# A change to a kernel

A Trainium2 kernel in raw Bass. Each change is traced through the code before it is run; then its result is given, and at the end why.

## The inputs

From the reference program:

~~~python
D_MODEL = 2048
BATCH = 1
SEQ = 256
DEPTH = 2
N_EVEN = (DEPTH + 1) // 2
N_ODD = DEPTH // 2
N_MEM = 256
ROPE_THETA = 500000.0
ROT_FRAC = 4
EPS = 1e-6
Q_BLOCK = 128
MLA_HEADS = 8
MLA_Q_RANK = 512
MLA_KV_RANK = 256
MLA_NOPE = 128
MLA_ROPE = 64
MLA_V = 128
MOBA_HEADS = 8
MOBA_DH = 128
MOBA_BLOCK = 256
MOBA_TOPK = 3
MOBA_QCHUNK = 32
SWA_HEADS = 16
SWA_KV_HEADS = 2
SWA_DH = 64
SWA_WINDOW = 128
DIL_HEADS = 6
DIL_DH = 128
DIL_PATTERNS = ((128, 1), (512, 4), (2048, 16))
MEM_HEADS = 4
MEM_DH = 128
MEMQ_W = MEM_HEADS * MEM_DH
EVEN_VW = MLA_HEADS * MLA_V + MOBA_HEADS * MOBA_DH + MEMQ_W
EVEN_SPLITS = (MLA_Q_RANK, MLA_KV_RANK, MLA_ROPE, 3 * MOBA_HEADS * MOBA_DH, MEMQ_W, EVEN_VW)
EVEN_IN = sum(EVEN_SPLITS)
ODD_VW = SWA_HEADS * SWA_DH + DIL_HEADS * DIL_DH + MEMQ_W
ODD_SPLITS = ((SWA_HEADS + 2 * SWA_KV_HEADS) * SWA_DH, 3 * DIL_HEADS * DIL_DH, MEMQ_W, ODD_VW)
ODD_IN = sum(ODD_SPLITS)
GRID_W = 64
CTX_LEN = 256
N_MIXERS = 2
N_LRU = (DEPTH + 1) // 2
def setup_inputs(seed=0):
    out = dict(first_inputs(seed))
    for name, value in second_inputs(seed + 1).items():
        if name != "x":
            out[name + "_2"] = value
    return out
def setup_inputs(seed=0):
    import zlib
    import numpy as np
    out = dict(_drawn_inputs(seed))
    spreads = {}
    factors = {'ev_norm_g': 8.0,
     'ev_q_norm_g': 8.0,
     'ev_kv_norm_g': 8.0,
     'ev_mem_norm_g': 8.0,
     'od_norm_g': 8.0,
     'od_sinks': 33.362,
     'od_mem_norm_g': 8.0,
     'final_norm_g': 2.807,
     'lru_conv_b_2': 3.117,
     'lru_gate_b_2': 25.695,
     'att_q_norm_2': 8.0,
     'att_k_norm_2': 8.0,
     'att_lambda_2': 6.981,
     'att_subln_2': 4.822}
    for name, (base, spread) in spreads.items():
        noise = np.random.default_rng([zlib.crc32(name.encode()), seed]).standard_normal(out[name].shape)
        drawn = base * np.exp(spread * noise) if base else spread * noise
        out[name] = __import__('jax').numpy.asarray(drawn.astype(out[name].dtype))
    for name, factor in factors.items():
        out[name] = (out[name] * factor).astype(out[name].dtype)
    return out
~~~

## The kernel

This version passes the check below. Parts that the changes do not touch are left out, as marked.

~~~python
import math
from contextlib import ExitStack
import numpy as np
import concourse.bass as bass
from concourse import mybir
F32 = mybir.dt.float32
F32R = mybir.dt.float32r
ACT = mybir.ActivationFunctionType
ALU = mybir.AluOpType
AX = mybir.AxisListType.X
P = 128
SEQ = 256
D = 2048
KT = D // P
TT = SEQ // P
EPS = 1e-6
NEG = -1e30
MLA_HEADS, MLA_QR, MLA_KVR, NOPE, ROPE, MLA_DV = 8, 512, 256, 128, 64, 128
# ... lines 19 to 22 left out
EV_CKV = MLA_QR
EV_KPE = EV_CKV + MLA_KVR
EV_LAT = EV_KPE + ROPE
# ... lines 26 to 40 left out
OD_IN = OD_GATE + OD_VW
EV_QA = EV_QKV
EV_KVA = EV_QA + MLA_HEADS * (NOPE + ROPE)
ATT_HEADS, ATT_DH = 16, 64
GROUPS = 4
LRU_C = 8.0
LAM_INIT = 0.8 - 0.6 * math.exp(-0.3 * 1)
CHUNK = 512
SLOTS = 8
HIS = 4
UNIT = 2 * CHUNK
# ... lines 52 to 104 left out
    for _name, _, _n in _tile:
# ... lines 106 to 114 left out
    def s_at(self, tt, kt=0):
# ... lines 116 to 145 left out
        for _ in range(places.count(k)):
# ... lines 147 to 161 left out
EV_PRE, OD_PRE = (6, 11), (0, 2)
EV_FILL, OD_FILL = (0, 2, 4, 9, 1, 3, 5, 10, 7), (1, 9, 3, 4, 5, 6, 10, 11, 7)
# ... lines 164 to 208 left out
for _stage, _n in (("od_out", 36), ("lru_in", 64), ("lru_out", 40), ("att_in", 128), ("att_out", 32)):
    _queue([(_stage, u) for u in range(_n)])
POS = {unit: at for at, unit in enumerate(RING)}
assert len(POS) == len(RING)
# ... lines 213 to 219 stand in the diff
    SPLIT_BEFORE.append(sum(_made))
    if _name == "mod":
        LO_BY.append(None)
# ... lines 223 to 226 left out
SPLIT_UNITS = [U for U, by in enumerate(LO_BY) if by is not None]
# ... lines 228 to 239 left out
EVICTED = ([(stage, c) for stage in ("mkv0", "mkv1", "ev_a") for c in range(2)] + [("ev_b", c) for c in EV_PRE + EV_FILL]
# ... lines 241 to 252 left out
LAST_OF = {multiplied(*chunk) - 1: chunk for chunk in EVICTED}
# ... lines 254 to 284 left out
YT = [("ev", p, 4 + j % 4) for j, p in enumerate((8, 9))] + [("ev", p, 2 + p % 2) for p in (4, 5, 6, 7)] + [("ev", p, 6 + p % 2) for p in range(4)] \
    + [("od", p, (0, 4, 5, 2, 4, 5, 2, 4, 5)[p]) for p in range(9)]
YT_AT = {(layer, p): j for j, (layer, p, _) in enumerate(YT)}
# ... lines 288 to 294 stand in the diff
    with ctx:
        def sb(name, shape, dtype=F32, owner=ctx):
            return owner.enter_context(nc.sbuf_tensor(name, shape, dtype))
        def sem(name):
            return ctx.enter_context(nc.semaphore(name))
        PS = ctx.enter_context(nc.psum_tensor("ps", [P, 8, CHUNK], F32))
        X = sb("x_res", [P, TT, D])
# ... lines 302 to 305 left out
        MODT = sb("mod_t", [P, 2, 48, 2])
        BC = sb("bcast", [P, 272])
        ST = sb("stats", [P, 9, 4])
        HS = sb("head_stats", [P, 2, 16])
        SC = sb("scalars", [P, 512])
# ... lines 311 to 326 left out
        BUF = sb("second_block", [P, 17536])
        FTH = sb("features_hi", [P, KT, 2 * SEQ], F32R)
        FTL = sb("features_lo", [P, KT, 2 * SEQ], F32R)
# ... lines 330 to 350 left out
        ident = const("ident")
        SUBG, QG, KG, SINK = BC[:, 0:128], BC[:, 128:192], BC[:, 192:256], BC[:, 256:272]
        MKV = MKVB[:].rearrange("p (l t c) -> p l t c", l=2, t=TT)
        HE = HB[:, 0:TT * EV_W].rearrange("p (t c) -> p t c", c=EV_W)
        HO = HB[:, 0:TT * OD_IN].rearrange("p (t c) -> p t c", c=OD_IN)
        MEMX = MEMB[:].rearrange("p (t d) -> p t d", t=TT)
        GR = GRB[:].rearrange("p (v c) -> p v c", c=P)
        HQ = AR[:, 0:TT * EV_LAT].rearrange("p (t c) -> p t c", c=EV_LAT)
# ... lines 359 to 367 left out
        S = a_s.rearrange("p (a c) -> p a c", a=2)
# ... lines 369 to 371 left out
        NM, LS, RL, ES, SN = (HS[:, :, j:j + 2] for j in (0, 2, 4, 6, 8))
        XN, CN, CX = (BUF[:, j * TT * D:(j + 1) * TT * D].rearrange("p (t d) -> p t d", t=TT) for j in range(3))
        FG = BUF[:, 12288:12288 + D]
        TMP_B = BUF[:, 14336:16384].rearrange("p (j c) -> p j c", j=4)
# ... lines 376 to 390 left out
        MSC = SC[:, 440:504]
        G_LAT, G_CTX, G_ATT = BUF[:, 12288:14336], BUF[:, 14336:16384], BUF[:, 0:D]
# ... lines 393 to 398 left out
        RQK = d_qk.rearrange("p (t c) -> p t c", t=6)
        RV = d_v.rearrange("p (t c) -> p t c", t=4)
        RG = d_g.rearrange("p (t c) -> p t c", t=2)
        DYT = d_y.rearrange("p (k s) -> p k s", s=SEQ)
# ... lines 403 to 405 left out
        OS = d_os.rearrange("p (t c) -> p t c", t=TT)
        DSQ = BUF[:, 13312:16384]
        DT1, DT2 = d_qkt[:, 0:512], d_qkt[:, 512:1024]
        DS48, DS8 = SC[:, 0:48], SC[:, 48:56]
        DYH, DYL = FTH[:, :, 0:SEQ], FTL[:, :, 0:SEQ]
        s_const, s_consta, s_rows, s_mem, s_x, s_bc, s_ctx, s_fg, s_cx2, s_out = map(sem, (
            "const_loaded", "first_const_loaded", "vector_rows_loaded", "mem_loaded", "x_loaded", "bcast_loaded",
            "ctx_loaded", "final_g_loaded", "ctx_loaded_again", "out_stored"))
        s_w = [sem(f"weights_landed{j}") for j in range(SLOTS)]
        s_hi, s_lo, s_lop, s_wused = map(sem, ("weights_hi", "weights_lo_by_vector", "weights_lo_by_gpsimd", "weight_units_used"))
        s_vt, s_vec, s_cond, s_cs = map(sem, ("vectors_transposed", "vectors_ready", "cond_hi", "cond_ready"))
        s_sq, s_sqc, s_ms, s_rt, s_rs = map(sem, ("squares_summed", "chunk_squares_summed", "mean_square", "root_taken", "rstd_ready"))
        s_xn, s_xt, s_tmp, s_xh, s_xl = map(sem, ("rows_normalized", "rows_transposed", "features_scaled", "features_hi", "features_lo"))
        s_gd, s_ge, s_rh, s_re = map(sem, ("chunk_first_tile_done", "chunk_evicted", "residual_gated", "residual_added"))
        s_rope, s_kpe, s_kpt = map(sem, ("rope_done", "kpe_transposed", "kpe_ready"))
        s_kd, s_kdt, s_kts, s_t1, s_qk, s_sc, s_sm, s_mx, s_ex, s_pt, s_pe, s_o, s_rl, s_ys, s_yt, s_yh, s_ye = map(sem, (
# ... lines 422 to 424 left out
        s_sk, s_sk2, s_l2 = map(sem, ("sink_shifted", "sink_max", "sink_added"))
        s_mods, s_modt, s_modd, s_msc = map(sem, ("mod_rows_ready", "mod_summed", "mod_ready", "mod_scale_ready"))
        s_dve = sem("vector_step")
        s_lam, s_exl, s_ltab, s_xg, s_xn0, s_xn1 = map(sem, (
            "lru_decay_ready", "lru_exp_ready", "lru_table_ready", "x_times_final_g", "rows0_chunk_normalized", "rows1_chunk_normalized"))
        SQUARED = np.cumsum([2, 2, 4, 2, 2]).tolist()
        s_gw = [sem(f"gate_weights_landed{b}") for b in range(2)]
        s_cv, s_xc, s_gt, s_sg, s_gs, s_ab, s_w2a, s_w2, s_sqr, s_ix, s_b, s_sn, s_hsum, s_y, s_bv = map(sem, (
            "lru_conv_tap", "lru_conv", "lru_gates", "lru_sigmoids", "lru_silu", "lru_a", "lru_a2", "lru_1ma2", "lru_sqrt",
            "lru_ix", "lru_b", "lru_scan", "lru_sum", "lru_y", "lru_block_vectors"))
        s_yhi, s_ylo = map(sem, ("y_hi", "y_lo"))
        s_dg, s_gb, s_gbe = map(sem, ("gate_diag", "gate_bcast", "gate_bcast_ready"))
        s_dqe, s_dstep, s_tstep, s_pstep, s_dm, s_dp0, s_qn = map(sem, (
            "diff_chunk_evicted", "diff_head_step", "diff_tail_step", "diff_prep_step", "diff_qk_ms", "diff_qk_root", "diff_qk_normal"))
        s_e1, s_e2, s_e3, s_e4, s_e5, s_e8, s_e9, s_e10, s_e11, s_oe = map(sem, (
# ... lines 440 to 452 stand in the diff
        def lo_made(U, i=None, per=0, turns=0):
            pool, before = LO_BY[U]
            return s_lop if pool else s_lo, at(before + 1 - turns * per, i, per)
# ... lines 456 to 458 left out
        def _(sp):
            sp.dma_start(CST[:], consts[:, 0:NCONST_ALL]).then_inc(s_const, 16)
            sp.dma_start(MEMX, t["mem"].rearrange("b (t p) d -> p (b t) d", p=P)).then_inc(s_mem, 16)
            for v, tile in enumerate(VECTORS):
                row = 0
                for name, layer, n in tile:
# ... lines 465 to 468 left out
                    sp.dma_start(GR[row:row + n, v, :], src.rearrange("(r c) -> r c", c=P)).then_inc(s_rows, 16)
                    row += n
            def unit(U, w, k0, nk, col, n, i=None, per=0):
                dst = raw(U, nk * n).rearrange("p (k n) -> p k n", k=nk)
                cols = col if i is None else sp.snap(col)
                if U + per >= SLOTS:
                    sp.wait_ge(*raw_free(U + per - SLOTS, i, per, 1 if per else 0))
                src = w.rearrange("(k p) n -> p k n", p=P)[:, k0:k0 + nk, bass.ds(cols, n)]
                sp.dma_start(dst, src).then_inc(s_w[U % SLOTS], 16)
# ... lines 478 to 483 left out
            def weights(U, stage, u):
# ... lines 485 to 492 left out
                else:
                    name, col = {"mkv0": ("ev_w_mem_kv", 0), "mkv1": ("od_w_mem_kv", 0), "ev_b": ("ev_w_in", EV_LAT), "uq": ("ev_w_uq", 0),
                                 "ukv": ("ev_w_ukv", 0), "ev_out": ("ev_w_out", 0), "od_b": ("od_w_in", 0), "od_out": ("od_w_out", 0)}[stage]
                    unit(U, t[name][0], 2 * j, 2, col + c * CHUNK, CHUNK)
            for U, (stage, u) in enumerate(RING[:FIRST_LOOPED]):
                weights(U, stage, u)
                if U == 3:
                    sp.dma_start(X[:], t["x"].rearrange("b (t p) d -> p (b t) d", p=P)).then_inc(s_x, 16)
                    sp.dma_start(CSTA[:], consts[:, NCONST_ALL:NCONST]).then_inc(s_consta, 16)
            gwv = t["lru_gate_w_2"][0].rearrange("d g n c e -> c d g n e")
            lw = t["lru_w_in_2"][0]
            def lru_units(i):
                loop = i is not None
                for b in range(2):
# ... lines 507 to 511 left out
                    if loop:
                        sp.wait_ge(s_gt, i * 2 + b - 1)
                    else:
                        sp.wait_ge(s_xn, 1)
                    for d in range(2):
                        for g in range(2):
                            sp.dma_start(GW[:, b, d * 2 + g, :], gwv[:, d, g, bass.ds(n, 1), :]).then_inc(s_gw[b], 16)
# ... lines 519 to 522 left out
            for u in range(KT // 2):
                unit(UNIT0["lru_out"] + 32 + u, t["lru_w_out_2"][0], u * 2, 2, 3 * CHUNK, CHUNK)
            def att_units(i=None):
                for j in range(4):
                    for u in range(8):
                        unit(UNIT0["att_in"] + j * 8 + u, t["att_w_in_2"][0], u * 2, 2, j * D if i is None else i * CHUNK + j * D,
                             CHUNK, i, 32)
            att_units()
            with sp.Fori(1, GROUPS) as i:
                att_units(i)
            for j, (c, u) in enumerate(OUT_UNITS[:16]):
                unit(UNIT0["att_out"] + j, t["att_w_out_2"][0], u * 2, 2, c * CHUNK, CHUNK)
            with sp.Fori(2, 4) as i:
                for u in range(8):
# ... lines 537 to 545 stand in the diff
                pe.wait_ge(*lo_made(U, i, per))
            def multiply(U, k0, nk, kt, n, tiles, x, i=None, per=0, hold=None, order=None, tile_done=None):
                split_ready(U, i, per)
                k_first, k_last = order or (0, kt - 1)
                wh, wl = (w.rearrange("p (k n) -> p k n", k=nk) for w in (high(U, nk * n), low(U, nk * n)))
                for m, bank in tiles:
                    if hold is not None and m in hold:
                        pe.wait_ge(*hold[m])
                    for k in range(k0, k0 + nk):
                        xh, xl = x(k, m)
                        for j, (a, w) in enumerate(((xh, wh), (xh, wl), (xl, wh))):
                            mm = pe.matmul(PS[:, bank, 0:n], a, w[:, k - k0, :], start=(k == k_first and j == 0), stop=(k == k_last and j == 2))
                    if tile_done is not None and m == tiles[0][0]:
                        mm.then_inc(tile_done, 1)
                mm.then_inc(s_wused, 1)
# ... lines 561 to 564 left out
            def xt(k, m):
                cols = slice(k * SEQ + m * P, k * SEQ + (m + 1) * P)
                return ATH[:, cols], ATL[:, cols]
            def project(stage, u, x=xt):
# ... lines 569 to 572 left out
                multiply(POS[stage, u], 2 * j, 2, kt, unit_width(stage, u) // 2, tiles, lambda k, m: x(k0 + k, m), hold=hold,
                         tile_done=s_gd if POS[stage, u] in LAST_OF else None)
# ... lines 575 to 586 left out
            def to_features(rows, first=0, count=8, before=None):
                for j in range(first, first + count):
                    q = fills[0]
                    if q >= 4:
                        pe.wait_ge(s_tmp, q - 3)
                    if before is not None:
                        before(j)
                    for k in range(2):
                        for tt in range(TT):
                            col = (k * TT + tt) * P
                            mm = pe.transpose(PS[:, 4 + q % 4, col:col + P], rows(tt, 2 * j + k), ident)
                    mm.then_inc(s_xt, 1)
                    fills[0] += 1
            def tiles_of(rows):
                return lambda tt, k: rows[:, tt, k * P:(k + 1) * P]
            def features_ready(ahead=0):
                pe.wait_ge(s_xl, fills[0] - ahead)
# ... lines 604 to 730 left out
            def mem1(k, m):
                cols = slice(k * SEQ + m * P, k * SEQ + (m + 1) * P)
# ... lines 733 to 922 left out
            product("lru_out", 0, KT, CHUNK, all_tiles(0), lru_y)
# ... lines 924 to 927 left out
            product("lru_out", 1, KT, CHUNK, all_tiles(1), ft)
            pe.wait_ge(s_re, RES0["lru_out"] + 1)
            product("lru_out", 2, KT, CHUNK, all_tiles(2), ft)
            pe.wait_ge(s_re, RES0["lru_out"] + 2)
            product("lru_out", 3, KT, CHUNK, [(2, 2), (3, 3)], ft)
            lat = fills[0]
# ... lines 934 to 943 left out
            def att_unit(i, u):
                part, v = divmod(u, 8)
# ... lines 946 to 959 left out
                else:
                    tiles = [(2, 0), (3, 1)]
                    if v == 0:
                        pe.wait_ge(s_dqe, i * 4 + 6)
                if isinstance(i, int):
                    multiply(UNIT0["att_in"] + 32 * (i + 1) + u, 2 * v, 2, KT, CHUNK, tiles, ft, hold=hold)
                else:
                    multiply(UNIT0["att_in"] + 32 + u, 2 * v, 2, KT, CHUNK, tiles, ft, i, 32, hold)
            def qk_transposes(i, j):
                if j == 0:
                    pe.wait_ge(s_qn, i + 2)
                    wait(s_dye, i + 1)
# ... lines 972 to 978 left out
            def scores(i, s, ahead=0):
                j, tt = divmod(s, 2)
                if s == 0:
                    pe.wait_ge(s_dqe, i * 4 + (4 * ahead + 3))
# ... lines 983 to 990 left out
            def weights_transposes(i, s):
                pe.wait_ge(s_e8, i * 8 + (s + 1))
                if s >= 1:
                    pe.wait_ge(s_e10, i * 8 + s)
# ... lines 995 to 1004 stand in the diff
                                   start=(kt == 0), stop=(kt == 3))
                mm.then_inc(s_e11, 1)
            def y_transposes(i, bank):
                pe.wait_ge(s_oy, i + 1)
                for j in range(4):
                    for tt in range(TT):
                        col = (j % 2 * TT + tt) * P
                        mm = pe.transpose(PS[:, bank + j // 2, col:col + P], OS[:, tt, j * P:(j + 1) * P], ident)
                mm.then_inc(s_dyt, 1)
            def projections_behind(i, heads):
                for u in range(16, 24):
                    att_unit(i, u)
                if heads:
                    pe.wait_ge(s_dqe, i * 4 + 6)
                    y_transposes(i, 2)
# ... lines 1020 to 1024 left out
                    att_unit(i, 28 + j)
                    qk_transposes(i, j)
            for u in range(8):
                if u == 0:
# ... lines 1029 to 1041 stand in the diff
                    if s < 7:
                        scores(i, s + 1)
                    att_unit(i, 2 * s)
                    weights_transposes(i, s)
                    att_unit(i, 2 * s + 1)
                    weights_values(i, s)
                projections_behind(i, True)
            with pe.Fori(0, GROUPS - 2) as i:
                heads_behind(i)
            heads_behind(GROUPS - 2)
            def att_y(k, m):
                return DYH[:, k, m * P:(m + 1) * P], DYL[:, k, m * P:(m + 1) * P]
            def out_unit(j):
# ... lines 1055 to 1079 stand in the diff
                    pe.wait_ge(s_re, RES0["att_out"] + c - 1)
                out_unit(j)
        @block.scalar
        def _(act):
            act.dma_start(SUBG, t["att_subln_2"][0].unsqueeze(0).to_broadcast([P, 128])).then_inc(s_bc, 16)
            act.dma_start(QG, t["att_q_norm_2"][0].unsqueeze(0).to_broadcast([P, 64])).then_inc(s_bc, 16)
            act.dma_start(KG, t["att_k_norm_2"][0].unsqueeze(0).to_broadcast([P, 64])).then_inc(s_bc, 16)
            act.dma_start(LV, t["att_lambda_2"][0].rearrange("a b -> (a b)").unsqueeze(0).to_broadcast([P, 256])).then_inc(s_bc, 16)
            act.dma_start(SINK, t["od_sinks"][0].unsqueeze(0).to_broadcast([P, 16])).then_inc(s_bc, 16)
            def hi(U, n=UNIT, i=None, per=0):
# ... lines 1090 to 1092 left out
                act.copy(high(U, n), raw(U, n)).then_inc(s_hi, 1)
            def his(stage, units, n=UNIT, i=None, per=0):
                for u in units:
                    hi(UNIT0[stage] + u, n, i, per)
# ... lines 1097 to 1102 left out
            def squares(r, rows, junk):
                for j, row in enumerate(rows):
                    if SQUARED[r] - len(rows) + j:
                        act.wait_ge(s_sq, SQUARED[r] - len(rows) + j)
                    act.activation(junk[:, 0:row.shape[-1]], row, ACT.Square, accum_out=ST[:, r, j:j + 1]).then_inc(s_sq, 1)
            sums = [0]
            def chunk_squares(tiles, sums_of, c, junk):
                for tt in range(TT):
                    if sums[0]:
                        act.wait_ge(s_sqc, sums[0])
                    act.activation(junk, tiles[:, tt, c * CHUNK:(c + 1) * CHUNK], ACT.Square, accum_out=sums_of[:, tt, c:c + 1]).then_inc(s_sqc, 1)
# ... lines 1114 to 1118 left out
            def scale_features(scale, shift, tmp, first=0, count=8):
                for j in range(first, first + count):
                    q = fills[0]
                    fills[0] += 1
                    act.wait_ge(s_xt, q + 1)
                    if q >= 4:
                        act.wait_ge(s_xl, q - 3)
                    for k in range(2):
                        ins = act.activation(tmp[:, q % 4, k * SEQ:(k + 1) * SEQ], PS[:, 4 + q % 4, k * SEQ:(k + 1) * SEQ], ACT.Identity,
                                             scale=scale(2 * j + k), bias=0.0 if shift is None else shift(2 * j + k))
                    ins.then_inc(s_tmp, 1)
            def evict(stage, c):
                act.wait_ge(s_gd, EVICTED.index((stage, c)) + 1)
                r, j0, n, silu = {"mkv0": 0, "mkv1": 0, "ev_a": 1, "ev_b": 1, "uq": 2, "ukv": 2, "od_b": 3, "od_c": 3}[stage], 0, CHUNK, False
                cols = slice(c * CHUNK, (c + 1) * CHUNK)
                if stage in ("mkv0", "mkv1"):
                    rows = MKV[:, 0 if stage == "mkv0" else 1]
                elif stage == "ev_a":
                    rows, cols, n = HQ, slice(EV_CKV, EV_LAT) if c else slice(0, MLA_QR), EV_LAT - EV_CKV if c else MLA_QR
                elif stage == "ev_b":
                    rows, silu = HE, c >= EV_GATE // CHUNK
                elif stage == "uq":
                    rows, cols = HE, slice(EV_QA + c * CHUNK, EV_QA + (c + 1) * CHUNK)
                elif stage == "ukv":
                    rows, j0, cols = HE, 2, slice(EV_KVA + c * CHUNK, EV_KVA + (c + 1) * CHUNK)
                elif stage == "od_b":
                    rows, silu = HO, c >= OD_GATE // CHUNK
                else:
                    rows, silu, n, cols = HO, True, OD_IN % CHUNK, slice(OD_IN // CHUNK * CHUNK, OD_IN)
# ... lines 1148 to 1298 left out
            mod_scale = lambda j: (lambda k: MSC[:, 16 * j + k:16 * j + k + 1])
            mod_shift = lambda l, w: (lambda k: MODT[:, l, k, w:w + 1])
# ... lines 1301 to 1314 left out
            def rows1_normalized(c):
                cols = slice(c * CHUNK, (c + 1) * CHUNK)
# ... lines 1317 to 1326 left out
            def y_hi(first, count, dest, src):
                for k in range(first, first + count):
                    act.copy(dest[:, k, :], src[:, k, :]).then_inc(s_yhi, 1)
# ... lines 1330 to 1356 left out
            def gate_rows_out(dest, j, bank):
                act.wait_ge(s_gb, j + 1)
                act.copy(dest[:, j % 4 * CHUNK:(j % 4 + 1) * CHUNK], PS[:, bank, :]).then_inc(s_gbe, 1)
# ... lines 1360 to 1394 left out
            def att_hi(i, units):
                for u in units:
                    hi(UNIT0["att_in"] + 32 + u if not isinstance(i, int) else UNIT0["att_in"] + 32 * (i + 1) + u, UNIT,
                       None if isinstance(i, int) else i, 32)
            def take_chunk(i, part, dest, tiles, bank, silu=False):
                act.wait_ge(s_wused, i * 32 + (UNIT0["att_in"] + 32 + 8 * part + 8))
                for m in range(tiles):
                    ins = act.activation(dest[:, m, :], PS[:, bank + m, :], ACT.Silu) if silu else act.copy(dest[:, m, :], PS[:, bank + m, :])
                ins.then_inc(s_dqe, 1)
            def exponentials(i, s, ahead=0):
                act.wait_ge(s_e4, i * 8 + (8 * ahead + s + 1))
                for c in range(2):
                    ins = act.activation(DE[:, s % 2, c, :], PS[:, 4 + c, :], ACT.Exp, bias=NM[:, s % 2, c:c + 1],
                                         accum_out=LS[:, s % 2, c:c + 1])
# ... lines 1409 to 1412 left out
            def outputs_root(i):
                act.wait_ge(s_om, i + 1)
                act.activation(DS8, DS8, ACT.Sqrt).then_inc(s_or, 1)
            def outputs_out(i, bank):
                act.wait_ge(s_dyt, i + 1)
                for j in range(2):
                    y = DYT[:, 4 * i + 2 * j:4 * i + 2 * j + 2, :] if isinstance(i, int) else DYT[:, bass.ds(i * 4 + 2 * j, 2), :]
                    ins = act.copy(y, PS[:, bank + j, :].rearrange("p (k s) -> p k s", k=2))
                ins.then_inc(s_dye, 1)
            def qk_out(i, j):
                act.wait_ge(s_e1, i * 4 + (j + 5))
                act.copy(DQK[:, j, 0:CHUNK], PS[:, 2, :])
                act.copy(DQK[:, j, CHUNK:CHUNK + SEQ], PS[:, 3, 0:SEQ]).then_inc(s_e2, 1)
            def projections_behind(i, heads, tail=False):
# ... lines 1427 to 1436 left out
                take_chunk(i, 2, RV, 4, 4)
                for u in range(28, 32):
                    att_hi(i, [u])
                    if tail:
                        y_hi(2 * (u - 28), 2, DYH, DYT)
                if tail:
                    act.wait_ge(s_dye, GROUPS - 1)
                for j in range(4):
                    att_hi(i, [32 + j])
                    if tail and j < 2:
                        y_hi(8 + 2 * j, 2, DYH, DYT)
                    qk_out(i, j)
# ... lines 1449 to 1460 stand in the diff
                    if s < 7:
                        exponentials(i, s + 1)
                    att_hi(i, [2 * s + 4])
                    weights_out(i, s)
                    att_hi(i, [2 * s + 5])
                    if s == 3:
                        take_chunk(i, 0, RQK[:, 4:6, :], 2, 2)
                projections_behind(i, True, tail)
            with act.Fori(0, GROUPS - 2) as i:
# ... lines 1470 to 1490 stand in the diff
        def _(dve):
            steps = [0]
            def link(ins):
# ... lines 1494 to 1496 left out
            def lo(U, n=UNIT, i=None, per=0):
                dve.wait_ge(s_hi, at(SPLIT_BEFORE[U] + 1, i, per))
                dve.tensor_tensor(out=low(U, n), in0=raw(U, n), in1=high(U, n).bitcast(F32),
                                  op=ALU.subtract).then_inc(s_lo, 1)
            def los(stage, units, n=UNIT, i=None, per=0):
                for u in units:
                    if i is not None or not LO_BY[UNIT0[stage] + u][0]:
                        lo(UNIT0[stage] + u, n, i, per)
# ... lines 1505 to 1517 left out
            def mean_square_of_chunks(r, sums_of, summed):
                dve.wait_ge(s_sqc, summed)
                link(dve.tensor_reduce(ST[:, r, 0:TT], sums_of, AX, ALU.add))
                dve.tensor_scalar(ST[:, r, 0:TT], ST[:, r, 0:TT], 1.0 / D, EPS, ALU.mult, ALU.add).then_inc(s_ms, 1)
            def rstd(r, n):
                dve.wait_ge(s_rt, r + 1)
                dve.reciprocal(ST[:, r, 0:n], ST[:, r, 0:n]).then_inc(s_rs, 1)
            fills = [0]
            def split_features(dest_hi, dest_lo, tmp, first=0, count=8, off=0):
                for j in range(first, first + count):
                    q = fills[0]
                    fills[0] += 1
                    dve.wait_ge(s_tmp, q + 1)
                    src, h = tmp[:, q % 4, :], dest_hi(j + off)
                    if len(h.shape) == 3:
                        src = src.rearrange("p (k s) -> p k s", k=2)
                    dve.tensor_copy(h, src).then_inc(s_xh, 1)
                    dve.wait_ge(s_xh, q + 1)
                    dve.tensor_tensor(out=dest_lo(j + off), in0=src, in1=h.bitcast(F32), op=ALU.subtract).then_inc(s_xl, 1)
            def rope(name, x, table, rot, lead):
# ... lines 1538 to 1542 left out
                def part(v, first, end):
                    return v[:, :, :, first:end] if len(lead) == 2 else v[:, :, first:end]
# ... lines 1545 to 1607 left out
            def y_lo_of(layer, p):
                j = YT_AT[layer, p]
                cols = slice(2 * p * SEQ, (2 * p + 2) * SEQ)
# ... lines 1611 to 1754 left out
            done = 0
            for c, u in ((0, 3), (1, 13), (2, 29)):
# ... lines 1757 to 1759 left out
                done = n
# ... lines 1761 to 1805 left out
            part = lambda T, c: (lambda j: T[:, 2 * j:2 * j + 2, c * SEQ:(c + 1) * SEQ])
# ... lines 1807 to 1811 left out
            last = slice(3 * CHUNK, 4 * CHUNK)
# ... lines 1813 to 1831 left out
            def rows0_normalized(c):
                cols = slice(c * CHUNK, (c + 1) * CHUNK)
# ... lines 1834 to 1861 left out
            def recur(n):
# ... lines 1863 to 1874 left out
                dve.tensor_tensor(out=HSC[:, 0, :], in0=HSC[:, 0, :], in1=HSC[:, 1, :], op=ALU.add).then_inc(s_hsum, 1)
# ... lines 1876 to 1878 left out
            def y_lo(first, count, dest_hi, dest_lo, src, base):
                for k in range(first, first + count):
                    dve.wait_ge(s_yhi, base + k + 1)
                    dve.tensor_tensor(out=dest_lo[:, k, :], in0=src[:, k, :], in1=dest_hi[:, k, :].bitcast(F32),
                                      op=ALU.subtract).then_inc(s_ylo, 1)
# ... lines 1884 to 1888 left out
            for tt in range(TT):
                ins = dve.scalar_tensor_tensor(out=X[:, tt, :], in0=X[:, tt, :], scalar=ST[:, 5, tt:tt + 1], in1=FG, op0=ALU.mult, op1=ALU.mult)
# ... lines 1891 to 1893 left out
                    decays(block_n(b, i), b)
                    conv(block_n(b + 1, i), 1 - b)
                    recur(block_n(b, i))
# ... lines 1897 to 1903 stand in the diff
            y_lo(4, KT - 5, FTH, FTL, YL, 0)
            los("lru_out", range(4, 6))
            y_lo(KT - 1, 1, FTH, FTL, YL, 0)
            def gate_diagonals(j, layer, w):
                if j >= 2:
                    dve.wait_ge(s_gb, j - 1)
                for k in range(4):
                    ins = dve.tensor_scalar(DIAG(j)[:, k, :], ident, MODT[:, layer, 2 * KT + 4 * (j % 4) + k, w:w + 1], None, ALU.mult)
                ins.then_inc(s_dg, 1)
            def gated_residual(stage, c, used, tiles, gates, bank, rows, scratch, again=0):
                cols = slice(c * CHUNK, (c + 1) * CHUNK)
                q = RES0[stage] + c + again
                dve.wait_ge(s_wused, used)
                dve.wait_ge(s_gbe, rows)
                dve.wait_ge(s_re, q)
                for m in range(len(tiles)):
                    ins = dve.tensor_tensor(out=scratch[:, m * CHUNK:(m + 1) * CHUNK], in0=PS[:, bank + m, :], in1=gates[m][:, cols], op=ALU.mult)
                ins.then_inc(s_rh, 1)
                dve.wait_ge(s_rh, q + 1 - RES0["lru_out"])
                for m in range(len(tiles)):
                    x = tiles[m][:, cols]
                    ins = dve.tensor_tensor(out=x, in0=scratch[:, m * CHUNK:(m + 1) * CHUNK], in1=x, op=ALU.add)
                ins.then_inc(s_re, 1)
            def lru_residual(c, first=0, count=4, again=0):
                tiles = [CX[:, 0, :], CX[:, 1, :], X[:, 0, :], X[:, 1, :]][first:first + count]
                gated_residual("lru_out", c, multiplied("lru_out", c + again), tiles, [G_CTX, G_CTX, G_LAT, G_LAT][first:first + count],
                               4 * ((c + 1) % 2) + first, 8, BUF[:, 4096:6144], again)
# ... lines 1931 to 1962 left out
            PER_HEADS, PER_TAIL, PER_PREP = 8 * 3, 5, 12
            def linker(s, i, per):
                done = [0]
                def link(ins):
                    done[0] += 1
                    ins.then_inc(s, 1)
                    dve.wait_ge(s, i * per + done[0])
                return link, done
            def att_lo(i, units):
                for u in units:
                    U = UNIT0["att_in"] + 32 + u if not isinstance(i, int) else UNIT0["att_in"] + 32 * (i + 1) + u
                    if not LO_BY[U][0]:
                        lo(U, UNIT, None if isinstance(i, int) else i, 32)
# ... lines 1976 to 1986 left out
            def output(i, s):
                dve.wait_ge(s_e11, i * 8 + (s + 1))
                dve.tensor_copy(OS[:, s % 2, s // 2 * P:(s // 2 + 1) * P], PS[:, 7, 0:P]).then_inc(s_oe, 1)
            oflat = OS[:].rearrange("p t c -> p (t c)")
            oh = oflat.rearrange("p (g c) -> p g c", c=P)
            def outputs_square(i, link):
                dve.wait_ge(s_oe, i * 8 + 8)
                link(dve.tensor_tensor(out=DSQ[:, 0:1024], in0=oflat, in1=oflat, op=ALU.mult))
                link(dve.tensor_reduce(DS8, DSQ[:, 0:1024].rearrange("p (g c) -> p g c", c=P), AX, ALU.add))
                dve.tensor_scalar(DS8, DS8, 1.0 / P, EPS, ALU.mult, ALU.add).then_inc(s_om, 1)
            def outputs_gate(i, link):
                dve.wait_ge(s_or, i + 1)
                link(dve.reciprocal(DS8, DS8))
                link(dve.tensor_tensor(out=oh, in0=oh, in1=DS8.unsqueeze(2).to_broadcast([P, 8, P]), op=ALU.mult))
                link(dve.tensor_tensor(out=oh, in0=oh, in1=SUBG.unsqueeze(1).to_broadcast([P, 8, P]), op=ALU.mult))
                dve.tensor_tensor(out=oflat, in0=oflat, in1=RG[:].rearrange("p t c -> p (t c)"), op=ALU.mult).then_inc(s_oy, 1)
# ... lines 2003 to 2030 left out
            def projections_behind(i, heads, tail=False):
                att_lo(i, [20])
                if heads:
                    link, done = linker(s_tstep, i, PER_TAIL)
# ... lines 2035 to 2040 left out
                link, done = linker(s_pstep, i + 1, PER_PREP)
# ... lines 2042 to 2049 left out
                att_lo(i, [26])
                qk_rotate(4, link)
                att_lo(i, [27])
                qk_rotate(5, link)
                assert done[0] == PER_PREP
                for u in range(28, 32):
                    att_lo(i, [u])
                    if tail:
                        y_lo(2 * (u - 28), 2, DYH, DYL, DYT, KT)
                for j in range(4):
                    if j == 2:
                        maxima(i, 0, 1)
# ... lines 2062 to 2072 stand in the diff
                for s in range(8):
                    combine(i, s, link)
                    if s < 7:
                        maxima(i, s + 1)
                    att_lo(i, [2 * s + 4, 2 * s + 5])
                    output(i, s)
                assert done[0] == PER_HEADS
                projections_behind(i, True, tail)
            with dve.Fori(0, GROUPS - 2) as i:
                heads_behind(i)
# ... lines 2083 to 2107 stand in the diff
            att_residual(1)
# ... lines 2109 to 2115 stand in the diff
                pool.wait_ge(s_hi, at(SPLIT_BEFORE[U] + 1, i, 8))
                pool.tensor_tensor(out=low(U), in0=raw(U), in1=high(U).bitcast(F32),
                                   op=ALU.subtract).then_inc(s_lop, 1)
            pool.wait_ge(s_rope, roped("swa0"))
# ... lines 2120 to 2132 left out
            for c in range(3):
                cols = slice(c * CHUNK, (c + 1) * CHUNK)
                pool.wait_ge(s_re, RES0["od_out"] + c + 1)
# ... lines 2136 to 2141 left out
            for b in range(2):
                for u in range(4):
                    weights_lo(UNIT0["lru_in"] + 4 * b + u)
            with pool.Fori(0, KT // 2 - 1) as i:
                for b in range(2):
                    lru_ix(b, i)
                    for u in range(4):
                        weights_lo(UNIT0["lru_in"] + 4 * b + 8 + u, i)
# ... lines 2150 to 2155 stand in the diff
                    weights_lo(UNIT0[stage] + u)
_INS = ("x", "mem", "ev_norm_g", "ev_w_in", "ev_q_norm_g", "ev_w_uq", "ev_kv_norm_g", "ev_w_ukv", "ev_mem_norm_g",
        "ev_w_mem_kv", "ev_w_out", "od_norm_g", "od_w_in", "od_sinks", "od_mem_norm_g", "od_w_mem_kv", "od_w_out",
        "final_norm_g", "c_2", "ctx_2", "c_ctx_2", "mod_w_2", "mod_b_2", "norm_g_2", "lru_w_in_2", "lru_conv_w_2",
# ... lines 2160 to 2175 left out
~~~

## The check

Each version is built for the chip and then run in the instruction-level simulator with its race detector on. The run must end, and the outputs must be finite and agree with the reference within bounds. A version can fail by a data race, a semaphore race, a deadlock, NaN or inf, wrong values, a read of memory that it has not written, or a refusal by the build. The simulator fills memory that was never written with NaN and refuses most reads of bytes that still belong to an earlier tile. The race detector takes semaphore waits and drains, with what follows from them, as order. Queue order serves between TensorE's matmuls and transposes, except in the row-tile case below; on another engine it does not order a compute instruction's write after an earlier compute instruction's read, whatever the distance. It also counts as data races, when nothing orders them, two engines on one PSUM bank and 32-partition quadrant, reads included; two matmuls from different row tiles of one tiling mode into one bank and quadrant; and two Pool instructions in which different Q7 cores both read or both write the same 16 partitions, the cores being counted from each operand's start partition. A wait on an engine's compute instruction covers its earlier compute instructions. Most reads of SBUF or PSUM bytes last written under another tensor's name are refused, padding included.

## Change 1, to the kernel above

~~~diff
--- before.py
+++ after.py
@@ -213,7 +213,7 @@
 UNIT0 = {stage: POS[stage, 0] for stage in ("od_out", "lru_in", "lru_out", "att_in", "att_out")}
 LO_BY = []
 def shared_lo(name, u):
-    return u % 2 == 1 and (name == "lru_out" and u >= 32 or name == "att_in" and u < 16)
+    return name == "lru_out" and u < 4 or u % 2 == 1 and (name == "lru_out" and u >= 32 or name == "att_in" and u < 16)
 SPLIT_BEFORE = []
 _made = [0, 0]
 for _name, _u in RING:
@@ -288,7 +288,8 @@
 RES0 = {"ev_out": 0, "od_out": 4, "lru_out": 8, "att_out": 13}
 MODS_BEFORE_MLA = sum(POS["mod", 8 * m + 7] < POS["ukv", 0] for m in range(N_MOD))
 FEATURES_LAT, FEATURES_OD, FEATURES_CTX = 24, 27, 35
-LAT_BEHIND = {2: (0, 1), 3: (2,), 4: (3, 4), 5: (5,), 6: (6,), 7: (7,)}
+LAT_BEHIND = {2: (), 3: (0, 1), 4: (2, 3), 5: (4,), 6: (5, 6), 7: (7,)}
+ROWS_IN_KEYS = {5: (0, 1), 6: (2, 3), 7: (4, 5), 8: (6,), 9: (7,)}
 CTX_BEHIND = {28: (4,), 30: (5,), 32: (6,), 34: (7, 2), 35: (0, 1, 3)}
 def build(nc, t, consts, out):
     ctx = ExitStack()
@@ -440,13 +441,14 @@
             "diff_qk_transposed", "diff_qk_ready", "diff_scores", "diff_max", "diff_exp", "diff_weights",
             "diff_w_transposed", "diff_w_ready", "diff_o", "diff_o_ready"))
         s_om, s_or, s_oy, s_dyt, s_dye = map(sem, ("diff_o_ms", "diff_o_root", "diff_y", "diff_y_transposed", "diff_y_ready"))
+        s_osq = sem("diff_o_square")
         N_CONST_BC = 5
         S_ROWS = 16 * sum(len(tile) for tile in VECTORS)
         OUT_AHEAD = 6
         OUT_UNITS = ([(c, u) for c in range(2) for u in range(OUT_AHEAD)] + [(c, u) for c in range(2) for u in range(OUT_AHEAD, 8)]
                      + [(c, u) for c in range(2, 4) for u in range(8)])
         OUT_DONE = [max(j for j, unit in enumerate(OUT_UNITS) if unit[0] == c) + 1 for c in range(4)]
-        OUT_FILL = ((0, 1), (2,), (3, 4), (5,), (6, 7), (8,), (9, 10), (11,))
+        OUT_FILL = ((0,), (1, 2), (3,), (4, 5), (6,), (7, 8), (9,), (10, 11))
         block = ctx.enter_context(nc.Block())
         def landed(U, i=None, per=0):
             return at(16 * (U // SLOTS + 1), i, 16 * per // SLOTS)
@@ -537,9 +539,15 @@
                     unit(UNIT0["att_out"] + u, t["att_w_out_2"][0], u * 2, 2, i * CHUNK, CHUNK, i, 8)
             ov = out.rearrange("b (t p) d -> p (b t) d", p=P)
             for c in range(4):
-                sp.wait_ge(s_re, RES0["att_out"] + c + 1)
-                sp.dma_start(ov[:, :, c * CHUNK:(c + 1) * CHUNK], X[:, :, c * CHUNK:(c + 1) * CHUNK]).then_inc(s_out, 16)
-            sp.wait_ge(s_out, 64)
+                cols = slice(c * CHUNK, (c + 1) * CHUNK)
+                if c < 3:
+                    sp.wait_ge(s_re, RES0["att_out"] + c + 1)
+                    sp.dma_start(ov[:, :, cols], X[:, :, cols]).then_inc(s_out, 16)
+                else:
+                    for tt in range(TT):
+                        sp.wait_ge(s_re, RES0["att_out"] + 4 + tt)
+                        sp.dma_start(ov[:, tt, cols], X[:, tt, cols]).then_inc(s_out, 16)
+            sp.wait_ge(s_out, 80)
         @block.tensor
         def _(pe):
             def split_ready(U, i=None, per=0):
@@ -995,10 +1003,13 @@
                 for kt in range(4):
                     mm = pe.transpose(PS[:, 6, kt * P:(kt + 1) * P], DE[:, s % 2, 0, kt * P:(kt + 1) * P], ident)
                 mm.then_inc(s_e9, 1)
+            last = GROUPS - 1
             def weights_values(i, s):
                 pe.wait_ge(s_e10, i * 8 + (s + 1))
                 if s >= 1:
                     pe.wait_ge(s_oe, i * 8 + s)
+                    if i is last:
+                        pe.wait_ge(s_osq, s)
                 j = s // 2
                 for kt in range(4):
                     mm = pe.matmul(PS[:, 7, 0:P], DPT[:, s % 2, kt * P:(kt + 1) * P], RV[:, kt, j * P:(j + 1) * P],
@@ -1029,13 +1040,14 @@
                     pe.wait_ge(s_re, RES0["att_out"] - 1)
                 pe.wait_ge(s_xl, lat + u + 1)
                 att_unit(-1, u)
-                if u == 4:
+                for j in ROWS_IN_KEYS.get(u, ()):
                     pe.wait_ge(s_xn, 5)
-                if u >= 4:
-                    to_features(tiles_of(CN), 2 * (u - 4), 2)
-            features_ready()
+                    to_features(tiles_of(CN), j, 1)
             for u in range(8, 16):
+                pe.wait_ge(s_xl, lat + 8 + (u - 8) + 1)
                 att_unit(-1, u)
+                for j in ROWS_IN_KEYS.get(u, ()):
+                    to_features(tiles_of(CN), j, 1)
             projections_behind(-1, False)
             def heads_behind(i):
                 for s in range(8):
@@ -1055,25 +1067,31 @@
                 c, u = OUT_UNITS[j]
                 if c == 0:
                     pe.wait_ge(s_ylo, KT + 2 * u + 2)
-                multiply(UNIT0["att_out"] + j, 2 * u, 2, KT, CHUNK, [(m, 2 * ((c + 1) % 2) + m) for m in range(TT)], att_y)
-            last = GROUPS - 1
+                multiply(UNIT0["att_out"] + j, 2 * u, 2, KT, CHUNK, [(m, 2 * ((c + 1) % 2) + m) for m in range(TT)], att_y,
+                         tile_done=s_gd if j == len(OUT_UNITS) - 1 else None)
             pe.wait_ge(s_e2, 4 * GROUPS)
             for s in range(8):
                 if s < 7:
                     scores(last, s + 1)
-                for j in OUT_FILL[s]:
+                if s:
+                    weights_values(last, s - 1)
+                for n, j in enumerate(OUT_FILL[s]):
                     if j == OUT_AHEAD:
                         pe.wait_ge(s_dqe, 4 * GROUPS)
-                    if j == OUT_FILL[s][-1] and len(OUT_FILL[s]) > 1:
+                    out_unit(j)
+                    if n == 0:
                         weights_transposes(last, s)
-                    out_unit(j)
-                if len(OUT_FILL[s]) == 1:
-                    weights_transposes(last, s)
-                weights_values(last, s)
+            weights_values(last, 7)
             for j in range(8, 12):
                 gate_row(j, 4 + j % 2, j - 1 if j >= 10 else 0)
             pe.wait_ge(s_oe, 8 * GROUPS)
-            y_transposes(last, 6)
+            for q in range(2):
+                pe.wait_ge(s_oy, GROUPS + q)
+                for j in range(2 * q, 2 * q + 2):
+                    for tt in range(TT):
+                        col = (j % 2 * TT + tt) * P
+                        mm = pe.transpose(PS[:, 6 + q, col:col + P], OS[:, tt, j * P:(j + 1) * P], ident)
+                mm.then_inc(s_dyt, 1)
             for j in range(2 * OUT_AHEAD, len(OUT_UNITS)):
                 c, u = OUT_UNITS[j]
                 if c >= 2 and u == 0:
@@ -1449,12 +1467,14 @@
                     if j == 2:
                         exponentials(i, 0, 1)
                 take_chunk(i, 3, RG, 2, 0, silu=True)
-            att_hi(-1, range(5, 8))
-            for j in range(4):
-                att_hi(-1, [8 + j])
-                scale_features(mod_scale(3), mod_shift(1, 1), TMP_B, 2 * j, 2)
-            take_chunk(-1, 0, RQK[:, 4:6, :], 2, 2)
-            att_hi(-1, range(12, 20))
+            att_hi(-1, range(5, 10))
+            for u, behind in ROWS_IN_KEYS.items():
+                if u == 7:
+                    take_chunk(-1, 0, RQK[:, 4:6, :], 2, 2)
+                for j in behind:
+                    scale_features(mod_scale(3), mod_shift(1, 1), TMP_B, j, 1)
+                att_hi(-1, [5 + u])
+            att_hi(-1, range(15, 20))
             projections_behind(-1, False)
             def heads_behind(i, tail=False):
                 for s in range(8):
@@ -1470,21 +1490,27 @@
                 heads_behind(i)
             heads_behind(GROUPS - 2, True)
             last = GROUPS - 1
+            def output_squares(s):
+                act.wait_ge(s_e11, last * 8 + s + 1)
+                g = s % 2 * 4 + s // 2
+                act.activation(BUF[:, 1920:2048], PS[:, 7, 0:P], ACT.Square, accum_out=DS8[:, g:g + 1]).then_inc(s_osq, 1)
             for s in range(8):
                 if s < 7:
                     exponentials(last, s + 1)
-                if len(OUT_FILL[s]) > 1:
-                    his("att_out", [OUT_FILL[s][0] + 4])
+                if s:
+                    output_squares(s - 1)
+                his("att_out", [OUT_FILL[s][0] + 4])
                 weights_out(last, s)
-                his("att_out", [OUT_FILL[s][-1] + 4])
-            for j in range(8, 10):
+                his("att_out", [j + 4 for j in OUT_FILL[s][1:]])
+            output_squares(7)
+            act.wait_ge(s_osq, 8)
+            outputs_root(last)
+            for j in range(8, 12):
                 gate_rows_out(G_ATT, j, 4 + j % 2)
-            outputs_root(last)
-            for j in range(10, 12):
-                gate_rows_out(G_ATT, j, 4 + j % 2)
-            outputs_out(last, 6)
-            act.wait_ge(s_dye, GROUPS)
-            y_hi(2 * OUT_AHEAD, KT - 2 * OUT_AHEAD, DYH, DYT)
+            for q in range(2):
+                k = 2 * OUT_AHEAD + 2 * q
+                act.wait_ge(s_dyt, GROUPS + q)
+                act.copy(DYH[:, k:k + 2, :], PS[:, 6 + q, :].rearrange("p (k s) -> p k s", k=2)).then_inc(s_yhi, 2)
             with act.Fori(2, 4) as i:
                 his("att_out", range(8), i=i, per=8)
         @block.vector
@@ -1897,7 +1923,6 @@
             decays(block_n(KT - 2), 0)
             conv(block_n(KT - 1), 1)
             recur(block_n(KT - 2))
-            los("lru_out", range(0, 4))
             y_lo(0, 4, FTH, FTL, YL, 0)
             decays(block_n(KT - 1), 1)
             recur(block_n(KT - 1))
@@ -2062,11 +2087,12 @@
                     att_lo(i, [32 + j])
                     if tail and j < 2:
                         y_lo(8 + 2 * j, 2, DYH, DYL, DYT, KT)
-            att_lo(-1, range(5, 8))
-            for j in range(4):
-                att_lo(-1, [8 + j])
-                split_features(part(FTH, 0), part(FTL, 0), TMP_B, 2 * j, 2)
-            att_lo(-1, range(12, 20))
+            att_lo(-1, range(5, 10))
+            for u, behind in ROWS_IN_KEYS.items():
+                for j in behind:
+                    split_features(part(FTH, 0), part(FTL, 0), TMP_B, j, 1)
+                att_lo(-1, [5 + u])
+            att_lo(-1, range(15, 20))
             projections_behind(-1, False)
             def heads_behind(i, tail=False):
                 link, done = linker(s_dstep, i, PER_HEADS)
@@ -2083,25 +2109,49 @@
             heads_behind(GROUPS - 2, True)
             last = GROUPS - 1
             link, done = linker(s_dstep, last, PER_HEADS)
+            tail_link, _ = linker(s_tstep, last, PER_TAIL)
             for s in range(8):
                 combine(last, s, link)
                 if s < 7:
                     maxima(last, s + 1)
+                if s:
+                    output(last, s - 1)
                 los("att_out", [j + 4 for j in OUT_FILL[s]])
-                output(last, s)
-                if s == 2:
+                if s == 1:
+                    dve.wait_ge(s_dqe, 4 * GROUPS)
+                    tail_link(dve.tensor_tensor(out=RG[:].rearrange("p t (j c) -> p (t j) c", c=P), in0=RG[:].rearrange("p t (j c) -> p (t j) c", c=P),
+                                                in1=SUBG.unsqueeze(1).to_broadcast([P, 8, P]), op=ALU.mult))
                     dve.wait_ge(s_e2, 4 * GROUPS)
-                if s in (2, 3):
-                    gate_diagonals(8 + s - 2, 1, 0)
-            link, done = linker(s_tstep, last, PER_TAIL)
-            outputs_square(last, link)
+                if s in (3, 4):
+                    gate_diagonals(8 + s - 3, 1, 0)
+            output(last, 7)
+            dve.wait_ge(s_osq, 8)
+            dve.tensor_scalar(DS8, DS8, 1.0 / P, EPS, ALU.mult, ALU.add).then_inc(s_om, 1)
+            dve.wait_ge(s_or, GROUPS)
+            tail_link(dve.reciprocal(DS8, DS8))
+            dve.wait_ge(s_oe, 8 * GROUPS)
+            for q in range(2):
+                for j in range(2 * q, 2 * q + 2):
+                    for tt in range(TT):
+                        o, g = OS[:, tt, j * P:(j + 1) * P], tt * 4 + j
+                        ins = dve.scalar_tensor_tensor(out=o, in0=o, scalar=DS8[:, g:g + 1], in1=RG[:, tt, j * P:(j + 1) * P],
+                                                       op0=ALU.mult, op1=ALU.mult)
+                ins.then_inc(s_oy, 1)
             for j in range(10, 12):
                 gate_diagonals(j, 1, 0)
-            outputs_gate(last, link)
-            y_lo(2 * OUT_AHEAD, KT - 2 * OUT_AHEAD, DYH, DYL, DYT, KT)
+            for q in range(2):
+                k = 2 * OUT_AHEAD + 2 * q
+                dve.wait_ge(s_yhi, KT + k + 2)
+                dve.tensor_tensor(out=DYL[:, k:k + 2, :], in0=PS[:, 6 + q, :].rearrange("p (k s) -> p k s", k=2),
+                                  in1=DYH[:, k:k + 2, :].bitcast(F32), op=ALU.subtract).then_inc(s_ylo, 2)
             def att_residual(c):
                 gated_residual("att_out", c, UNIT0["att_out"] + OUT_DONE[c], [X[:, 0, :], X[:, 1, :]], [G_ATT, G_ATT], 2 * ((c + 1) % 2), 12,
                                BUF[:, 13312:14336])
+            def last_residual(tt):
+                if tt == 0:
+                    dve.wait_ge(s_gd, len(EVICTED) + 1)
+                gated_residual("att_out", 3, UNIT0["att_out"] + OUT_DONE[3] - (1 - tt), [X[:, tt, :]], [G_ATT], tt, 12,
+                               BUF[:, 13312 + tt * CHUNK:13824 + tt * CHUNK], tt)
             los("att_out", range(16, 18))
             att_residual(0)
             los("att_out", range(18, 20))
@@ -2109,7 +2159,8 @@
             los("att_out", range(20, 28))
             att_residual(2)
             los("att_out", range(28, 32))
-            att_residual(3)
+            last_residual(0)
+            last_residual(1)
         @block.gpsimd
         def _(pool):
             def weights_lo(U, i=None):
@@ -2150,6 +2201,8 @@
                     pool.wait_ge(s_y, i * 2 + (b + 3))
                     block_vectors(b, i * 2 + (b + 2))
             lru_ix(KT - 2)
+            for u in range(4):
+                weights_lo(UNIT0["lru_out"] + u)
             lru_ix(KT - 1)
             for stage, units in (("lru_out", range(33, 40, 2)), ("att_in", range(1, 16, 2))):
                 for u in units:
~~~

### Trace

1. Hunks in order.
- `shared_lo`: lru_out units 0-3 go to Pool.
- `LAT_BEHIND` is rescheduled; `ROWS_IN_KEYS` is new, for CN rows in att_in units 5-9, fills in banks 4-7.
- `s_osq` is new; `OUT_FILL` is regrouped.
- SP: the last output chunk is stored per tile, `s_out` to 80.
- PE: `last` moved up, `weights_values` waits on `s_osq`; keys interleaved with transposes; `s_gd` on the last unit; weights_values delayed one step; y transposes in two halves (banks 6, 7).
- ACT: rows schedule; `output_squares` reads bank 7 and writes DS8 and BUF 1920:2048; gate rows; DYH straight from PSUM with `s_yhi` +2.
- DVE: lru_out los removed; RG premultiplied by SUBG; output delayed; gate in halves; DYL from PSUM; `last_residual`.
- Pool: four `weights_lo(lru_out)` added.

2. Lo counts. `SPLIT_BEFORE` and `LO_BY` are built from `RING` order. Pool's order is the lru_in units, lru_out 0-3, then lru_out 33, 35, ..., which is ring order. DVE's `los("lru_out", range(0, 4))` is removed, so neither counter doubles. Could Pool block before `lru_ix(KT - 1)`? It waits on `s_hi` for units that DVE awaited before `decays(block_n(KT - 1), 1)`, so those his did not depend on that decay. Closed.

3. Rows in keys. PE transposes rows 0,1 after unit 5, 2,3 after 6, 4,5 after 7, 6 after 8, and 7 after 9. Unit 8 waits `s_xl >= lat + 9`, which is row 0; unit 9 waits lat+10, row 1; unit 15 waits lat+16, row 7, transposed long before. ACT takes chunk 0 before scaling row 4; it needs units 0-7 used, and PE issues unit 7 before the row 4 transpose. His and los cover 5-9, 10-14, 15-19 without a gap. No cycle shows. The part 1 banks stand in left-out lines; the printed chunks use banks 2,3 for part 0, 4-7 for part 2 and 0,1 for part 3.

4. Tail counts. `s_oy` is 3 after groups 0-2, then 4 and 5; PE waits `GROUPS + q`, 4 and 5. `s_dyt` goes likewise, and ACT waits 4 and 5. `s_yhi` is KT+12 before, KT+14 after the first copy, KT+16 after the second; DVE waits `KT + k + 2` for k = 12, 14. The `s_ylo` increments of 2 give KT+14 and KT+16, as `out_unit` wants for u = 6, 7. An increment of 2 on a compute instruction sits uneasily with the Trainium skill's overview ("compute semaphores by 1"), but whether the builder enforces that for compute instructions is not stated. It remains a small risk of refusal.

5. Last residual. For tt=0, q = 13+3 = 16 and `s_re` becomes 17; for tt=1, q = 17 and it becomes 18. SP waits 17 and 18. `s_rh` waits are 9 and 10, after 5 lru and 3 att increments. `s_gd` reaches `len(EVICTED) + 1` at the end of tile 0 of the last unit. The DVE reads bank 0 while PE writes bank 1. Five stores of 16 give 80. Closed.

6. Schedule of the last group on PE. s=0: scores(1), unit 0, transposes(0). s=1: scores(2), `weights_values(last, 0)`, units 1 and 2, transposes(1). `weights_values(last, 1)` at s=2 waits `s_e10` 26, `s_oe` 25 and `s_osq` 1. DVE makes `s_oe` 25 by output(0) in its s=1; ACT makes `s_osq` 1 in its s=1, after exponentials(2), which waits on maxima(2). DVE does maxima(2) before output(0). PE scores(2) comes before weights_values(0). No cycle in the printed lines. `i is last` is true for the small int 3 and false for a loop register.

7. Write order of DS8 and the junk. DS8 was last read by `outputs_gate` of group 2, before `s_oy` 3; PE waited for that in `y_transposes`, so ACT's wait on `s_e11` 25 follows it. Successive junk writes are ordered: weights_values(s) waits `s_osq` s, then raises `s_e11`, on which the next square waits. What else occupies BUF 1920:2048 during the heads is in left-out lines 393-398.

8. PSUM bank 7. Who reads it after `weights_values(last, s)`? DVE, in `output`: `dve.wait_ge(s_e11, i * 8 + (s + 1))`, then `tensor_copy(OS..., PS[:, 7, 0:P])`, raising `s_oe`. ACT, in `output_squares`: `act.wait_ge(s_e11, last * 8 + s + 1)`, then an activation on `PS[:, 7, 0:P]`, raising `s_osq`. Both span 128 partitions, so all four quadrants. Both are released by the same increment: for s=0, `s_e11` 25. Does anything order one after the other?

9. Test of that question for s=0.
- Before its read, ACT has run exponentials(last, 2), whose wait on `s_e4` is met by DVE's maxima(last, 2).
- DVE issues output(last, 0) after that maxima, so the wait covers nothing of output.
- Before its read, DVE has run combine(last, 1) and maxima(last, 2); neither can follow ACT's square, which comes after exponentials(2) in ACT's queue, itself waiting for maxima(2).
- The only later waits on the two semaphores are PE's `pe.wait_ge(s_oe, i * 8 + s)` and `pe.wait_ge(s_osq, s)`, and these protect only the next write to bank 7.
- ACT waits nowhere on `s_oe` between exponentials(2) and the square, and DVE waits on `s_osq` first at 8, after `output(last, 7)`.

So the two reads are unordered.

10. Middle and last trips. For s=4 DVE's output(4) and ACT's square(4) both wait `s_e11` 29, with the same neighbours. For s=7 `output(last, 7)` precedes `dve.wait_ge(s_osq, 8)`, so that wait does not order it after the square; ACT calls `output_squares(7)` with no `s_oe` wait. All eight pairs are free. The Trainium skill's page "PSUM — Partial Sum Buffer" counts ScalarE read with VectorE read on one bank and quadrant as a collision that mostly returns wrong data, and the stated check counts it as a data race, reads included.

11. Other shared PSUM reads. In the DYH/DYL pair, ACT copies bank 6+q and DVE waits `s_yhi` KT+k+2 before its own read: ordered. Transposes into bank 7 for q=1 wait for `s_oy`, behind `s_osq` 8 and `s_oe` 32: ordered. RG is multiplied after `s_dqe` 16 and linked: ordered. The premultiplied RG with DS8 gives the same product as before.

12. Weighing. Counts, halves and schedules close, apart from the increment of 2 (a possible build refusal) and the unseen owner of BUF 1920:2048. The unordered ACT and DVE reads of PSUM bank 7 are present for every s of the last group, whatever the timing. The forecast is a data race by PSUM bank conflict.

Verdict before the run: it fails with a data race (chance of passing: 6 in 100).

### Result

The version failed with a data race.

~~~text
PsumBankConflict: PSUM bank conflict (core 0): Activation READ(ps) and the earlier DVE READ(ps) both use PSUM bank 7, partitions 0-31, and nothing orders them: the earlier instruction is DVE instruction #1795 and engine Activation is only synchronized with DVE instructions through #1794.
Prior Instruction I-18786 : DVE TensorCopy wait:S[diff_o]>=25 out=[dt.float32@second_block_set+16384:[[17536, 128], [1, 128]]] in=[dt.float32@ps_set+3584:[[4096, 128], [1, 128]]]  update:S[diff_o_ready]++1
Current Instruction I-15498 : ACT Activation wait:S[diff_o]>=25 out=[dt.float32@second_block_set+1920:[[17536, 128], [1, 128]], dt.float32@scalars_set+48:[[512, 128], [1, 1]]] in=[dt.float32@ps_set+3584:[[4096, 128], [1, 128]], 0, 1, 0] func=ActivationFunctionType.Square  update:S[diff_o_square]++1
~~~

## Trying a fix

Steps 8 to 10 found this: `diff_o` 25 releases both DVE's TensorCopy (instruction #1795) and ACT's Square on bank 7, while ACT is synchronized with DVE only through #1794. A repair can order each Square after its copy; a wait on `s_oe` in `output_squares` covers all eight.

~~~diff
--- before.py
+++ after.py
@@ -1493,4 +1493,5 @@
             def output_squares(s):
                 act.wait_ge(s_e11, last * 8 + s + 1)
+                act.wait_ge(s_oe, last * 8 + s + 1)
                 g = s % 2 * 4 + s // 2
                 act.activation(BUF[:, 1920:2048], PS[:, 7, 0:P], ACT.Square, accum_out=DS8[:, g:g + 1]).then_inc(s_osq, 1)
~~~

ACT now reads bank 7 after `output(last, s)`, and PE's wait on `s_osq` holds the next write, so DVE's next copy follows the Square. The printed lines show no cycle: `output(last, s - 1)` needs nothing that ACT holds back behind the new wait of its own Square. The left-out owner of BUF 1920:2048 and faults later in the tail remain the risk, since the run stopped at the first Square. Chance of passing: 85 in 100.

The patched version passed the check.

The pass confirms that one wait on `s_oe` before each Square closes the reported conflict and brings no deadlock in the simulator; the patched version was not run on a chip. The patch cures the fault: each DVE copy now completes before ACT reads bank 7. It gives up the overlap of those two reads, which the bank does not allow; for s=7 the Square also waits for the `los` that DVE issues before `output(last, 7)`. It makes the `s_e11` wait in `output_squares` redundant but harmless. The printed code shows no other place to mend.

## Why change 1 failed

The deciding rule is in the stated check and the Trainium skill's page "PSUM — Partial Sum Buffer": two engines on one bank and quadrant collide, reads included. A shared producer wait does not order its two readers, and a guard on the next write comes too late. In the printed lines of the kernel before the change, DVE alone read what `weights_values` puts in bank 7.

That page measured error 1004 and mostly wrong data for ScalarE-read with VectorE-read, so on a chip the failing version would raise that error and could read wrong data if the reads overlap; this kernel was not run there.

The trace in hindsight. The forecast was right, by the real cause, found in steps 8 to 10. Step 9 is false in "The only later waits on the two semaphores are PE's `pe.wait_ge(s_oe, i * 8 + s)` and `pe.wait_ge(s_osq, s)`". There are also `pe.wait_ge(s_oe, 8 * GROUPS)`, `act.wait_ge(s_osq, 8)`, `dve.wait_ge(s_osq, 8)` and `dve.wait_ge(s_oe, 8 * GROUPS)`; none orders a pair of reads. Step 6 is also false in "units 1 and 2, transposes(1)": the new loop calls `weights_transposes(last, s)` at `n == 0`, so the order is unit 1, transposes(1), unit 2; nothing in the verdict rests on it. The values 25 and 29 recount correctly.

The doubts about increments of 2 and about BUF 1920:2048 rested on unseen builder rules and left-out lines. The patched version keeps both, so the check accepts them; that settles nothing about the chip.

To carry over. When a change gives a PSUM bank and quadrant a second reader on another engine, look for an order between the two reads, by a direct wait or through a chain of waits: a shared producer wait and a guard on the next write leave their reads free to collide.
